# A change to a kernel

A Trainium2 kernel in raw Bass. Each change is traced through the code before it is run; then its result is given, and at the end why.

## The inputs

From the reference program:

~~~python
D_MODEL = 1024
BATCH = 1
SEQ = 1024
DEPTH = 1
HEAD_DIM = 64
N_SB_HEADS = 6
DIL_GROUPS = ((128, 1), (512, 4), (2048, 16))
HG = 2
N_DIL_HEADS = HG * len(DIL_GROUPS)
N_X_HEADS = 4
N_MEM = 256
D_FF = 2816
N_BUCKETS = 32
MAX_DISTANCE = 2048
Q_BLOCK = 128
EPS = 1e-6
N_BRANCH = 3
SB_W = N_SB_HEADS * HEAD_DIM
DIL_W = N_DIL_HEADS * HEAD_DIM
DIL_OUT_W = HG * HEAD_DIM
X_W = N_X_HEADS * HEAD_DIM
IN_COLS = 3 * SB_W + 3 * DIL_W + X_W + N_BRANCH * D_MODEL
kernel_name = "hybrid_gated_stickbreak_dilated_memory_macaron"
_drawn_inputs = setup_inputs
def setup_inputs(seed: int = 0) -> dict:
    key = jax.random.key(seed)
    ks = jax.random.split(key, 24)
    f32 = jnp.float32
    def w(k, shape, fan_in, mult=1.0):
        return jax.random.normal(k, shape, f32) * (mult * fan_in ** -0.5)
    def gain(k, shape):
        return 1.0 + 0.05 * jax.random.normal(k, shape, f32)
    return {
        "x": jax.random.normal(ks[0], (BATCH, SEQ, D_MODEL), f32),
        "mem": jax.random.normal(ks[1], (BATCH, N_MEM, D_MODEL), f32),
        "rel_bias": 0.2 * jax.random.normal(ks[2], (N_BUCKETS, N_DIL_HEADS), f32),
        "ffn1_norm": gain(ks[3], (DEPTH, D_MODEL)),
        "ffn1_w_gu": w(ks[4], (DEPTH, D_MODEL, 2 * D_FF), D_MODEL),
        "ffn1_w_down": w(ks[5], (DEPTH, D_FF, D_MODEL), D_FF),
        "mix_norm": gain(ks[6], (DEPTH, D_MODEL)),
        "mem_norm": gain(ks[7], (DEPTH, D_MODEL)),
        "w_in": w(ks[8], (DEPTH, D_MODEL, IN_COLS), D_MODEL),
        "w_mem_kv": w(ks[9], (DEPTH, D_MODEL, 2 * X_W), D_MODEL),
        "dil_q_gain": gain(ks[10], (DEPTH, HEAD_DIM)),
        "dil_k_gain": gain(ks[11], (DEPTH, HEAD_DIM)),
        "x_q_gain": gain(ks[12], (DEPTH, HEAD_DIM)),
        "x_k_gain": gain(ks[13], (DEPTH, HEAD_DIM)),
        "w_br_sb": w(ks[14], (DEPTH, SB_W, D_MODEL), SB_W),
        "w_br_dil": w(ks[15], (DEPTH, DIL_OUT_W, D_MODEL), DIL_OUT_W),
        "w_br_x": w(ks[16], (DEPTH, X_W, D_MODEL), X_W),
        "w_out": w(ks[17], (DEPTH, D_MODEL, D_MODEL), D_MODEL),
        "ffn2_norm": gain(ks[18], (DEPTH, D_MODEL)),
        "ffn2_w_gu": w(ks[19], (DEPTH, D_MODEL, 2 * D_FF), D_MODEL),
        "ffn2_w_down": w(ks[20], (DEPTH, D_FF, D_MODEL), D_FF),
    }
def setup_inputs(seed=0):
    import zlib
    import numpy as np
    out = dict(_drawn_inputs(seed))
    spreads = {}
    factors = {'rel_bias': 26.037,
     'ffn1_norm': 2.728,
     'mem_norm': 8.0,
     'dil_q_gain': 8.0,
     'dil_k_gain': 8.0,
     'x_q_gain': 8.0,
     'x_k_gain': 8.0,
     'ffn2_norm': 3.089}
    for name, (base, spread) in spreads.items():
        noise = np.random.default_rng([zlib.crc32(name.encode()), seed]).standard_normal(out[name].shape)
        drawn = base * np.exp(spread * noise) if base else spread * noise
        out[name] = jnp.asarray(drawn.astype(out[name].dtype))
    for name, factor in factors.items():
        out[name] = (out[name] * factor).astype(out[name].dtype)
    return out
~~~

## The kernel

This version passes the check below. Parts that the changes do not touch are left out, as marked.

~~~python
from contextlib import ExitStack
import numpy as np
import concourse.bass as bass
from concourse import mybir
P = 128
D = 1024
S = 1024
DT = D // P
FF = 2816
FT = FF // P
MEM = 256
MB = MEM // P
# ... lines 13 to 82 left out
PAIR_STEPS, SB_STEPS = 12, 36
def sb_step(s):
    p, i = divmod(s, PAIR_STEPS)
# ... lines 86 to 91 left out
def chain_first(s):
    return s % PAIR_STEPS in (0, 8)
def chain_last(s):
    return s % PAIR_STEPS in (7, 11)
# ... lines 96 to 98 left out
assert 4 * BESIDE == SB_STEPS
# ... lines 100 to 103 left out
def half_done(s):
    return s // 2 if s % 2 and s >= 0 else None
def is_v(half):
    return half is not None and half // 2 % 3 == 2
def xq_at(s):
    return (s - 28) // 2 if s >= 28 and s % 2 == 0 else None
def is_qk(half):
    return half is not None and half < 12 and half // 2 % 3 < 2
def halves_before(half, kind):
    return sum(kind(i) for i in range(half))
def layer(nc, x, mem, weights, gains, head_gains, rel_bias, consts, onehot, out):
    ctx = ExitStack()
    with ctx:
        base = -(-nc.sbuf_base // 64) * 64
        def at(name, off, shape, dt=F32):
            return nc.alloc_sbuf_tensor_at(name, shape, dt, offset=base + off)
        def sem(name):
            return ctx.enter_context(nc.semaphore(name))
        K = 1024
        XT = 0
        HH, HL = 32 * K, 64 * K
        RAW = 96 * K
        WH, WL = RAW + 4 * K * NRAW, RAW + 4 * K * (NRAW + NW)
        MISC = WL + 4 * K * NW
        AR = MISC + 7936
        xT = at("xT", XT, [P, DT, S])
        h_hi = at("h_hi", HH, [P, DT, S], F32R)
        h_lo = at("h_lo", HL, [P, DT, S], F32R)
        raw = at("raw", RAW, [P, NRAW, 1024])
        w_hi = at("w_hi", WH, [P, NW, 8, P], F32R)
        w_lo = at("w_lo", WL, [P, NW, 8, P], F32R)
        cst = at("cst", MISC, [P, 7, P])
        ident, _, _, ones, head_ones, sb_open, sb_shut = (cst[:, i, :] for i in range(7))
        mkT = at("mkT", MISC + 3584, [P, 2, MEM])
        mv = at("mv", MISC + 3584 + 2048, [P, MB, MEM])
        sm = MISC + 3584 + 4096
        g32 = at("g32", sm, [P, 4, DT])
        small = at("small", sm + 128, [P, 22])
        hg, m_ss, m_rs, x_low, x_den, x_rden = (small[:, i:i + w] for i, w in ((0, 4), (4, MB), (6, MB), (8, 4), (12, 4), (16, 4)))
        eps_d, eps_h = (small[:, i:i + 1] for i in range(20, 22))
        x_nat = at("x_nat", HH, [P, DT, 8, P])
        g_raw = at("g_raw", AR, [P, 4, DT])
        hg_raw = at("hg_raw", AR + 128, [P, 4])
        m_nat = at("m_nat", AR + 8 * K, [P, MB, D])
        m_sq = at("m_sq", AR + 44 * K, [P, D])
        mT = at("mT", AR + 24 * K, [P, DT, MEM])
        oh = at("oh", AR + 56 * K, [33, TOE])
        mT_hi = at("mT_hi", AR + 48 * K, [P, DT, MEM], F32R)
        mT_lo = at("mT_lo", AR + 24 * K, [P, DT, MEM], F32R)
        rel = at("rel", sm + 224, [33, 6])
        toe = at("toe", AR + 62 * K, [2, TOE])
        a_hi = at("a_hi", AR, [P, 2 * GT, S], F32R)
        a_lo = at("a_lo", AR + 16 * K, [P, 2 * GT, S], F32R)
        silu = at("silu", AR + 32 * K, [P, 2, S])
        glu = at("glu", AR + 40 * K, [P, 2, S])
        sq = at("sq", AR + 56 * K, [P, 2, S])
        acc = at("acc", AR + 64 * K, [P, S])
        rB = at("rB", AR + 68 * K, [P, S])
        pr_mem = [at(f"pr_mem{i}", AR + (4 + i) * K, [P, MEM]) for i in range(3)]
        pr_x = [at(f"pr_x{i}", AR + (56 + 4 * i) * K, [P, S]) for i in range(3)]
        sq_full, sq_lo = at("sq_full", XT + 28 * K, [P, S]), at("sq_lo", XT + 28 * K, [P, S], F32R)
        sq_hi = at("sq_hi", AR + 12 * K, [P, S], F32R)
        ones_r, head_r = at("ones_r", MISC + 3 * 512, [P, P], F32R), at("head_r", MISC + 4 * 512, [P, P], F32R)
        acc_hi = [None, at("acc_hi1", AR + 48 * K, [P, S], F32R), at("acc_hi2", AR, [P, S], F32R)]
        acc_lo = at("acc_lo", AR + 64 * K, [P, S], F32R)
        xq_sq_hi, xq_sq_lo = at("xq_sq_hi", AR + 36 * K, [P, 2, 512], F32R), at("xq_sq_lo", AR + 56 * K, [P, S], F32R)
        o_sb = at("o_sb", AR, [P, 3, S])
        o_dil = at("o_dil", AR + 12 * K, [P, S])
        d_or = at("d_or", AR + 12 * K, [P, S])
        o_x = at("o_x", AR + 16 * K, [P, 2, S])
        sb_qk = at("sb_qk", AR + 12 * K, [P, 2, 4, S], F32R)
        sb_v = [at("sb_v0", AR + 44 * K, [P, 8, P]), at("sb_v1", AR + 8 * K, [P, 8, P])]
# ... lines 176 to 182 stand in the diff
        d_pT = at("d_pT", AR + 24 * K, [P, 3, RES])
        d_p = at("d_p", AR + 28 * K + 512, [P, 3, RES])
        d_v2 = at("d_v2", AR + 33 * K, [P, 8, P])
        bias = at("bias", AR + 37 * K, [P, 2, BIAS_W])
        d_on = at("d_on", AR + 46 * K, [P, S])
        d_st = at("d_st", AR + 45 * K, [P, 2, 2, 2, 8])
        d_st0 = at("d_st0", AR + 45 * K + 256, [P, 2, 2, 8])
        d_low = at("d_low", AR + 45 * K + 384, [P, 2, 8])
        d_w = at("d_w", AR + 45 * K + 448, [P, 2, 2, 8])
        d_den = at("d_den", AR + 45 * K + 576, [P, 2, 2, 8])
        d_tot = at("d_tot", AR + 45 * K + 704, [P, 2, 8])
        d_rtot = at("d_rtot", AR + 45 * K + 768, [P, 2, 8])
        d_f = at("d_f", AR + 45 * K + 832, [P, 2, 2, 8])
        d_fB = at("d_fB", XT, [P, 2, S])
        x_q = at("x_q", AR + 48 * K, [P, 2, S])
        xq_kept_sums = at("xq_kept_sums", AR + 40 * K, [P, 2, 512])
        x_p = at("x_p", AR + 24 * K, [P, 4, MEM])
        x_pT = at("x_pT", AR + 28 * K, [P, MB, 512])
        oM_hi = at("oM_hi", AR + 24 * K, [P, BR, S], F32R)
        oM_lo = at("oM_lo", AR, [P, BR, S], F32R)
        gate = at("gate", AR + 50 * K, [P, 4, S])
        gate1 = at("gate1", XT + 8 * K, [P, 2, S])
        merged = at("merged", XT, [P, DT, S])
        x_back = at("x_back", AR + 24 * K, [P, DT, S])
        y_nat = at("y_nat", HH, [P, 8, D])
        ps = ctx.enter_context(nc.psum_tensor("ps", [P, 4, 1024], F32))
        x_keep = nc.dram_tensor("x_keep", (P, DT * S), F32, kind="Internal").ap()
        toe_row = nc.dram_tensor("toe_row", (2, TOE), F32, kind="Internal").ap()
        toe_keep = nc.dram_tensor("toe_keep", (2, P, TOE), F32, kind="Internal").ap()
        d_st_keep = nc.dram_tensor("d_st_keep", (2, 2, S), F32, kind="Internal").ap()
        d_f_keep = nc.dram_tensor("d_f_keep", (2, 2, S), F32, kind="Internal").ap()
        x_in = [sem(f"x_in{i}") for i in range(8)]
        mem_in, ident_in, cst_in, gain_in, hgain_in = (sem(n) for n in ("mem_in", "ident_in", "cst_in", "gain_in", "hgain_in"))
        onehot_in, rel_in = sem("onehot_in"), sem("rel_in")
        x0_in, x0_turned, x0_taken, h0_hi_done = sem("x0_in"), sem("x0_turned"), sem("x0_taken"), sem("h0_hi_done")
        consts_ready = sem("consts_ready")
        gains_ready = sem("gains_ready")
        raw_in = [sem(f"raw_in{i}") for i in range(NRAW)]
        hi_done, split_done, unit_done = sem("hi_done"), sem("split_done"), sem("unit_done")
        toe_done, toe_kept, toe_out, toe_spread = sem("toe_done"), sem("toe_kept"), sem("toe_out"), sem("toe_spread")
        bias_in = [sem("bias_in0"), sem("bias_in1")]
        m_ss_done, m_rs_done, m_scaled = sem("m_ss_done"), sem("m_rs_done"), sem("m_scaled")
        m_turned, mT_done, mT_hi_done, mT_split = sem("m_turned"), sem("mT_done"), sem("mT_hi_done"), sem("mT_split")
        x_turned, xT_done = sem("x_turned"), sem("xT_done")
        sq_done, acc_done, ss_done = sem("sq_done"), sem("acc_done"), sem("ss_done")
        ln_done, rstd_done, newton = sem("ln_done"), sem("rstd_done"), sem("newton")
        h_hi_done, h_ready = sem("h_hi_done"), sem("h_ready")
        gate_scaled, up_scaled, silu_done = sem("gate_scaled"), sem("up_scaled"), sem("silu_done")
        glu_done, a_hi_done, a_ready = sem("glu_done"), sem("a_hi_done"), sem("a_ready")
        down_done, down_added = sem("down_done"), sem("down_added")
        pr_copied, pr_sq_done = sem("pr_copied"), sem("pr_sq_done")
        pr_sq_hi_done, pr_sq_split, ones_ready = sem("pr_sq_hi_done"), sem("pr_sq_split"), sem("ones_ready")
        acc_hi_done, acc_split, xq_square_hi, xq_split = (sem(n) for n in ("acc_hi_done", "acc_split", "xq_square_hi", "xq_split"))
        pr_aux, pr_kept, pr_ln, pr_rstd, pr_newton, pr_final = (
            sem(f"pr_{n}") for n in ("aux", "kept", "ln", "rstd", "newton", "final"))
        x_kept, x_back_in = sem("x_kept"), sem("x_back_in")
        sb_z, sb_abs, sb_exp, sb_ln = sem("sb_z"), sem("sb_abs"), sem("sb_exp"), sem("sb_ln")
        tri_ready, sb_soft, sb_hi, sb_lo = sem("tri_ready"), sem("sb_soft"), sem("sb_hi"), sem("sb_lo")
        sb_exp_masked, sb_z_masked = sem("sb_exp_masked"), sem("sb_z_masked")
        sb_kept, sb_tri, sb_added, sb_rest, sb_a_ready, sb_av, sb_o = (
            sem(f"sb_{n}") for n in ("kept", "tri", "added", "rest", "a_ready", "av", "o"))
        bs_done, bs_copied, bs_turned, bs_v, qk_hi_done, qk_done = (
            sem(n) for n in ("bs_done", "bs_copied", "bs_turned", "bs_v", "qk_hi_done", "qk_done"))
        xq_square, xq_sums, xq_kept, xq_ln, xq_rstd, xq_newton, xq_final = (
            sem(f"xq_{n}") for n in ("square", "sums", "kept", "ln", "rstd", "newton", "final"))
        d_z, d_biased, d_exp, d_turned, d_pT_ready, d_pv, d_taken, d_o = (
            sem(f"d_{n}") for n in ("z", "biased", "exp", "turned", "pT_ready", "pv", "taken", "o"))
        d_st_out, d_st_in, d_f_out, d_f_in = (sem(f"d_{n}") for n in ("st_out", "st_in", "f_out", "f_in"))
        d_lowest, d_gaps, d_weighed, d_dens, d_total, d_inverse, d_factor, d_mixed = (
            sem(f"d_{n}") for n in ("lowest", "gaps", "weighed", "dens", "total", "inverse", "factor", "mixed"))
        xa_z, xa_low, xa_exp, xa_rden, xa_prob = (
            sem(f"xa_{n}") for n in ("z", "low", "exp", "rden", "prob"))
        xa_turned, xa_pT, xa_pv, xa_o = (sem(f"xa_{n}") for n in ("turned", "pT", "pv", "o"))
        o_hi_done, o_split = sem("o_hi_done"), sem("o_split")
        mg_taken, gate_done, gated_sum = sem("mg_taken"), sem("gate_done"), sem("gated_sum")
        br_done = sem("br_done")
        mg_hi_done, mg_split, out_read = sem("mg_hi_done"), sem("mg_split"), sem("out_read")
        x_added = sem("x_added")
        y_turned, y_ready, y_out = sem("y_turned"), sem("y_ready"), sem("y_out")
        early_half = sem("early_half")
        def after(eng, s, value):
            if not isinstance(value, int) or value > 0:
                eng.wait_ge(s, value)
        def at_turn(k, i, step=BODY):
            return k if i is None else step * i + k
        def o_tile(i):
            return o_sb[:, i, :] if i < 3 else o_dil[:, :] if i == 3 else o_x[:, i - 4, :]
        def merged_tile(m):
            return merged[:, (m + 4) % DT, :]
        def gate_tile(m, b):
            return gate1[:, b - 1, :] if m == 1 and b else gate[:, 3 if m == 1 else b, :]
        def v_dil(g):
            return d_v[:, g - 1] if g else d_v2
        def proj_dest(n):
            if n < 2:
                return mkT[:, n, :]
            if n < 4:
                return mv[:, :, (n - 2) * P:(n - 1) * P]
            if n < PR_DIL:
                return pr_x[n - PR_SB][:, :] if n < PR_SB + 2 else sb_v[0][:, :, :]
            if n < PR_DIL + 6:
                return d_qk[:, n - PR_DIL, :]
            return v_dil(n - PR_DIL - 5)[:, :, :]
        def proj_gain(n):
            return 3 if n < 2 else 2 if n < PR_DIL else 0 if n < PR_DIL + 3 else 1
# ... lines 288 to 294 stand in the diff
        def xq_bank(q):
            return beside_bank if q < 3 else ps[:, 0, 0:512]
        def half_of(half):
            b, c = divmod(half, 2)
            return b, slice(512 * c, 512 * c + 512)
        def qk_tile(half, low):
            b, cols = half_of(half)
            return sb_qk[:, (1 + b // 3) % 2, 2 * (b % 3) + low, cols]
        def rests_before(s):
            return s - chains_before(s)
        def bank(i):
            return ps[:, i // 2, (i % 2) * 512:(i % 2) * 512 + 512]
        def by_residue(a):
            return a.rearrange("q (p e r) -> q r e p", e=2, r=4)
        def from_residue(a):
            return a.rearrange("q (r e p) -> q p e r", r=4, e=2)
        def in_slots(a):
            return a.rearrange("q (r e p) -> q r e p", r=4, e=2)
        def is_residue(n):
            return n >= PR_DIL and ((n - PR_DIL) % 3 > 0 or n >= PR_DIL + 6)
        def d_block(n):
            return n % 2, n % 16 // 2, n >= 16
        def d_width(n):
            head, i, residue = d_block(n)
            return RES if residue else NAT if i else P
        def d_bias(n):
            head, i, residue = d_block(n)
            a = i % 2 * RES if residue else BIAS_W - d_width(n)
            return bias[:, head, a:a + d_width(n)]
        def d_stat(kind, n):
            head, i, residue = d_block(n)
            c = i % 2 * 4 + i // 2 if residue else i
            return d_st[:, kind, 0 if residue else 1, head, c:c + 1]
        def d_group(q):
            c = q % 2 * 512
            return ps[:, 3, c:c + 512], (d_on if q < 2 else d_or)[:, c:c + 512]
        block = ctx.enter_context(nc.Block())
        @block.sync
        def _(sp):
            sp.dma_start(x_nat[:, 0, 0:4], x[0:512, 0:P].rearrange("(b p) c -> p b c", p=P)).then_inc(x0_in, 16)
            sp.dma_start(x_nat[:, 0, 4:8], x[512:S, 0:P].rearrange("(b p) c -> p b c", p=P)).then_inc(x_in[0], 16)
            sp.dma_start(raw[:, 0, :], weights[0]).then_inc(raw_in[0], 16)
            for k in range(1, DT):
                sp.dma_start(x_nat[:, k], x[:, k * P:(k + 1) * P].rearrange("(b p) c -> p b c", p=P)).then_inc(x_in[k], 16)
                if k < NRAW:
                    sp.dma_start(raw[:, k, :], weights[k]).then_inc(raw_in[k], 16)
            sp.dma_start(m_nat[:], mem.rearrange("(b p) d -> p b d", p=P)).then_inc(mem_in, 16)
            sp.dma_start(cst[:, 1:7, :], consts[:, 1:7, :]).then_inc(cst_in, 16)
            sp.dma_start(hg_raw[:], head_gains).then_inc(hgain_in, 16)
            with sp.Fori(1, UNITS // NRAW) as i:
                for r in range(NRAW):
                    sp.wait_ge(split_done, NRAW * i + r - NRAW + 1)
                    sp.dma_start(raw[:, r, :], weights[bass.ds(NRAW * i + r, 1)].rearrange("a p n -> p (a n)")
                                 ).then_inc(raw_in[r], 16)
            for m in range(DT - 1):
                sp.wait_ge(y_ready, m + 1)
                sp.dma_start(out[:, m * P:(m + 1) * P].rearrange("(b p) c -> p b c", p=P),
                             y_nat[:, :, m * P:(m + 1) * P]).then_inc(y_out, 16)
            for half in range(2):
                sp.wait_ge(y_ready, DT + half)
                sp.dma_start(out[half * 512:half * 512 + 512, D - P:D].rearrange("(b p) c -> p b c", p=P),
                             y_nat[:, 4 * half:4 * half + 4, D - P:D]).then_inc(y_out, 16)
            sp.wait_ge(y_out, 16 * (DT + 1))
        @block.gpsimd
        def _(pool):
# ... lines 360 to 384 left out
            for s in range(SB_STEPS):
                if on_edge(s):
                    sb_mask(s)
                if xq_at(s) is not None:
                    xq_square_split(xq_at(s))
# ... lines 390 to 418 left out
        def _(act):
            def split_hi(k, i=None):
                if i is None and k >= UNITS:
                    return
                act.wait_ge(raw_in[k % NRAW], 16 * (at_turn(k // NRAW, i, BODY // NRAW) + 1))
                after(act, unit_done, at_turn(k, i) - NW + 1)
# ... lines 425 to 463 left out
            def proj_square(n):
                kind, w = PROJ[n]
                pr_sq, pr_rs, pr_vT = pr_mem if n < PR_SB else pr_x
                if kind == "norm" and n >= PR_DIL:
                    act.wait_ge(pr_copied, n + 1)
                    after(act, pr_kept, kept_before(n))
                    nc.scalar.activation(sq_full[:], proj_dest(n), ACT.Square).then_inc(pr_sq_done, 1)
                    nc.scalar.activation(sq_hi[:], proj_dest(n), ACT.Square).then_inc(pr_sq_hi_done, 1)
                elif kind == "norm":
                    act.wait_ge(pr_copied, n + 1)
                    after(act, pr_final, aux_before(n))
# ... lines 475 to 509 left out
            def memory_square(b):
                act.wait_ge(mem_in, 16)
                after(act, m_ss_done, b)
# ... lines 513 to 520 left out
                    nc.scalar.activation(h_hi[:, 0, 512:S], xT[:, 0, 512:S], ACT.Copy, scale=g32[:, 0, 0:1]).then_inc(h_hi_done, 1)
                    split_hi(1)
                else:
                    act.wait_ge(xT_done, k + 1)
                    gain_hi(k, 0)
                square(0, k)
                if k in (4, 5):
                    memory_square(k - 4)
                if k == 5:
                    act.wait_ge(m_ss_done, MB)
                    act.wait_ge(consts_ready, 2)
                    nc.scalar.activation(m_rs[:], m_ss[:], ACT.Ln, bias=eps_d[:, 0:1]).then_inc(m_rs_done, 1)
                    act.wait_ge(m_rs_done, 1)
                    nc.scalar.activation(m_rs[:], m_rs[:], ACT.Exp, scale=-0.5).then_inc(m_rs_done, 1)
                if k == 6:
                    act.wait_ge(m_rs_done, 2)
                    for b in range(MB):
                        nc.scalar.activation(m_nat[:, b, :], m_nat[:, b, :], ACT.Copy, scale=m_rs[:, b:b + 1]).then_inc(m_scaled, 1)
            split_hi(2)
            for k in range(DT):
                act.wait_ge(mT_done, k + 1)
                nc.scalar.activation(mT_hi[:, k, :], mT[:, k, :], ACT.Copy).then_inc(mT_hi_done, 1)
            split_hi(3)
            rstd(0)
            proj_square(0)
            split_hi(4)
            split_hi(5)
            proj_rstd(0)
            proj_square(1)
            split_hi(6)
            proj_rstd(1)
            silu_tile(0)
            act.dma_start(oh[:], onehot).then_inc(onehot_in, 16)
            split_hi(7)
            split_hi(8)
            silu_tile(1)
            split_hi(9)
            act.wait_ge(toe_kept, 2)
            act.dma_start(toe_row[:, :], toe[:, :]).then_inc(toe_out, 16)
            ffn(0, U_LOOP1 - 2 * GT)
            act.preload_act_table_set("natural_log_exp_and_others")
            act.wait_ge(toe_out, 16)
            for hh in range(2):
                act.dma_start(toe_keep[hh], toe_row[hh:hh + 1, :].to_broadcast([P, TOE])).then_inc(toe_spread, 16)
            for k in range(DT):
                act.wait_ge(down_added, DT * (NGRP - 1) + k + 1)
                gain_hi(k, 1)
                square(1, k)
            split_hi(U_SB - 1 + AHEAD)
            sums_hi(1)
            act.wait_ge(h_ready, 16)
            act.wait_ge(sq_done, 16)
            act.dma_start(x_keep[:, :], xT[:, :, :].rearrange("p k s -> p (k s)")).then_inc(x_kept, 16)
            rstd(1)
            def d_evacuate(n):
                w = d_width(n)
                act.wait_ge(d_turned, n + 1)
                after(act, d_pv, n - 2)
                nc.scalar.activation(d_pT[:, n % 3, 0:w], bank(2 + n % 2)[:, 0:w], ACT.Copy).then_inc(d_pT_ready, 1)
            def sb_explog(s):
                l, z = sb_l[:, s % 2, :, sb_step(s)[3]:], sb_scores_of(s)[:, :, sb_step(s)[3]:]
                act.wait_ge(sb_z, s + 1)
                after(act, sb_lo, s - 1)
# ... lines 584 to 590 stand in the diff
                    act.wait_ge(sb_exp_masked, edges_before(s) + 1)
                nc.scalar.activation(l, l, ACT.Ln, bias=1.0).then_inc(sb_ln, 1)
            def sb_weights(s):
                a = sb_weights_of(s)[:, :, sb_step(s)[3]:]
                act.wait_ge(sb_added, s + 1)
                nc.scalar.activation(a, a, ACT.Exp).then_inc(sb_a_ready, 1)
            def qk_hi(half):
                b, cols = half_of(half)
                act.wait_ge(bs_copied, half + 1)
                nc.scalar.activation(qk_tile(half, 0), pr_x[b % 3][:, cols], ACT.Copy).then_inc(qk_hi_done, 1)
            def xq_squares(q):
                b, cols = half_of(12 + q)
                act.wait_ge(bs_copied, 12 + q + 1)
                after(act, xq_final, q - 1)
                nc.scalar.activation(pr_x[0][:, cols], x_q[:, b - 6, cols], ACT.Square).then_inc(xq_square, 1)
                nc.scalar.activation(xq_sq_hi[:, q % 2, :], x_q[:, b - 6, cols], ACT.Square).then_inc(xq_square_hi, 1)
            def xq_factor(q):
                cols = half_of(q)[1]
                act.wait_ge(xq_kept, q + 1)
                after(act, xq_final, q - 1)
                nc.scalar.activation(pr_x[1][:, cols], xq_kept_sums[:, q % 2, :], ACT.Ln, bias=eps_h[:, 0:1]).then_inc(xq_ln, 1)
                act.wait_ge(xq_ln, q + 1)
                nc.scalar.activation(pr_x[1][:, cols], pr_x[1][:, cols], ACT.Exp, scale=-0.5).then_inc(xq_rstd, 1)
                act.wait_ge(xq_rstd, 2 * q + 1)
                nc.scalar.activation(pr_x[0][:, cols], pr_x[1][:, cols], ACT.Square).then_inc(xq_rstd, 1)
            projections(PR_SB, PR_DIL)
            act.wait_ge(x_kept, 16)
            sb_explog(0)
            sb_explog(1)
            for s in range(SB_STEPS):
                if s:
                    sb_weights(s - 1)
                if s + 2 < SB_STEPS:
                    sb_explog(s + 2)
                if is_qk(half_done(s - 1)):
                    qk_hi(half_done(s - 1))
                if s % 4 == 2:
                    split_hi(beside_unit(s // 4) + AHEAD)
                if xq_at(s + 2) is not None and s + 2 < SB_STEPS:
                    xq_squares(xq_at(s + 2))
                if xq_at(s) is not None:
                    xq_factor(xq_at(s))
            sb_weights(SB_STEPS - 1)
            def x_exp(n):
                act.wait_ge(xa_low, n + 1)
                after(act, xa_turned, 2 * n)
                for b in range(4):
                    nc.scalar.activation(x_p[:, b, :], ps[:, 0, b * MEM:(b + 1) * MEM], ACT.Exp, bias=x_low[:, b:b + 1], scale=-1.0,
                                         accum_out=x_den[:, b:b + 1]).then_inc(xa_exp, 1)
            x_exp(0)
            for n in range(9):
                p = PR_DIL + n
                if n == 1:
                    act.wait_ge(xq_final, 4)
                if n:
                    proj_square(p - 1)
                if n < 8:
                    split_hi(proj_unit(p) + AHEAD)
                if n < 8:
                    for b in range(MB):
                        act.wait_ge(xa_turned, 2 * n + b + 1)
                        after(act, xa_pv, n)
                        nc.scalar.activation(x_pT[:, b, :], ps[:, 1, 512 * b:512 * b + 512], ACT.Copy).then_inc(xa_pT, 1)
# ... lines 654 to 728 left out
        def _(dve):
            def split_lo(k, i=None):
                if i is None and k >= UNITS:
# ... lines 732 to 752 left out
            def ffn_gate(k, t, i=None):
                count = at_turn(t, i, 2 * GT)
                dve.wait_ge(unit_done, at_turn(k, i) + 1)
                after(dve, glu_done, count - 1)
                nc.vector.tensor_tensor(silu[:, t % 2, :], ps[:, 0, :], rB[:], ALU.mult).then_inc(gate_scaled, 1)
            def ffn_up(k, t, i=None):
                count = at_turn(t, i, 2 * GT)
                dve.wait_ge(unit_done, at_turn(k, i) + 1)
                after(dve, a_ready, count - 1)
# ... lines 762 to 821 left out
            def proj_copy(n):
# ... lines 823 to 826 left out
                if kind == "turn":
                    after(dve, pr_aux, aux_before(n))
# ... lines 829 to 971 left out
            def sb_out(s):
                p, c, j, a = sb_step(s)
                dve.wait_ge(sb_av, s + 1)
# ... lines 975 to 992 left out
            def v_out(half):
                b, cols = half_of(half)
                c = half % 2
                dve.wait_ge(bs_turned, halves_before(half + 1, is_v))
# ... lines 997 to 999 left out
            def xq_keep(q):
                dve.wait_ge(xq_sums, q + 1)
                after(dve, xq_newton, 3 * q - 5)
# ... lines 1003 to 1019 left out
            for s in range(SB_STEPS):
                if s:
                    sb_add(s - 1)
                if is_v(half_done(s - 1)):
                    v_out(half_done(s - 1))
                if xq_at(s) is not None:
                    xq_keep(xq_at(s))
                if xq_at(s - 2) in (0, 1):
                    xq_scale(xq_at(s - 2))
                if s + 1 < SB_STEPS:
# ... lines 1030 to 1032 left out
                if is_qk(half_done(s - 1)):
                    qk_lo(half_done(s - 1))
                if s and chain_last(s - 1):
                    sb_out(s - 1)
                if half_done(s) is not None:
                    beside_copy(half_done(s))
            sb_add(SB_STEPS - 1)
# ... lines 1040 to 1042 left out
            sb_out(SB_STEPS - 1)
# ... lines 1044 to 1075 left out
            for n in range(DN):
# ... lines 1077 to 1081 left out
                after(dve, d_turned, n - 2)
# ... lines 1083 to 1145 left out
            for at_, i in enumerate((0, 1, 2, 4, 5)):
# ... lines 1147 to 1158 left out
            for m in range(2, DT):
# ... lines 1160 to 1163 left out
                for i, b in enumerate(BR_TURN):
# ... lines 1165 to 1186 left out
        def _(pe):
            def mm(o, a, b, start, stop):
                return pe.matmul(o, a, b, start=start, stop=stop, skip_group_check=True)
            def product(pair, slot, hi, lo, width, tiles=DT, w0=0, there=None, k0=0, k1=None, read=None, to=0):
                halves = [(c, min(c + 512, width)) for c in range(0, width, 512)]
                for k in range(k0, tiles if k1 is None else k1):
# ... lines 1193 to 1200 left out
                    if read is not None and k < tiles - 1:
# ... lines 1202 to 1228 left out
            def gate_or_up(part, k, t, i=None):
                pe.wait_ge(split_done, at_turn(k, i) + 1)
                after(pe, (gate_scaled, up_scaled)[part], at_turn(t, i, 2 * GT))
                product(part, k % NW, hh, hl, S).then_inc(unit_done, 1)
            def gate_or_up_part(part, k, t, k0, k1):
                if k0 == 0:
                    pe.wait_ge(hi_done, k + 1)
                    after(pe, (gate_scaled, up_scaled)[part], t)
# ... lines 1237 to 1254 left out
            def down(g, k, slot, i=None, finish=None):
# ... lines 1256 to 1259 left out
                for m in range(DT):
                    pair = 2 + m % 2
                    if m >= 2 or i is None:
# ... lines 1263 to 1319 left out
            def proj(n, hi, lo, there=None, k0=0, k1=DT):
                kind, w = PROJ[n]
                if k0 == 0:
                    pe.wait_ge(split_done, proj_unit(n) + 1)
                    if n < PR_DIL:
                        if n == PR_DIL - 1:
                            pe.wait_ge(newton, 4)
                        else:
                            after(pe, pr_copied, n - 1)
                    else:
                        pe.wait_ge(pr_copied, n if n == PR_DIL else n - 1)
                        after(pe, pr_kept, kept_before(n - 1))
# ... lines 1332 to 1339 left out
            def proj_aux(n):
# ... lines 1341 to 1354 left out
                if kind != "copy" and n < PR_DIL:
                    after(pe, pr_final, a)
# ... lines 1357 to 1365 left out
            def turn_x(k):
                pe.wait_ge(x_in[k], 16)
                after(pe, xT_done, k - 1)
# ... lines 1369 to 1442 left out
            def sb_scores(s):
                p, c, j, a = sb_step(s)
                after(pe, sb_kept, s - 1)
                if s % PAIR_STEPS == 0:
                    pe.wait_ge(qk_done, 2 + 4 * p)
                for i, (k, q) in enumerate(((2, 0), (2, 1), (3, 0))):
                    for h in range(2):
                        r = h * HD
                        last = mm(ps[:, s % 2, 512 * h + a:512 * h + 512], sb_qk[r:r + HD, p % 2, k, j * P:(j + 1) * P],
                                  sb_qk[r:r + HD, p % 2, q, 512 * c + a:512 * c + 512], i == 0, i == 2)
                last.then_inc(sb_z, 1)
            def sb_within(s):
                a = sb_step(s)[3]
                if chain_first(s):
                    after(pe, sb_added, s)
# ... lines 1458 to 1464 left out
            def sb_carry(s):
                a = sb_step(s)[3]
                if chain_last(s):
                    return
                pe.wait_ge(sb_added, s + 1)
                for part in (sp_hi, sp_lo):
                    for h in range(2):
                        last = mm(carry(h)[:, a:], tri[:, 1, :], part[:, s % 2, h, a:], False, True)
                last.then_inc(sb_rest, 1)
            def sb_values(s):
                p, c, j, a = sb_step(s)
                if chain_first(s):
                    after(pe, sb_o, chains_before(s))
                if s % PAIR_STEPS == 0 and p:
                    pe.wait_ge(bs_v, 2 * p)
                pe.wait_ge(sb_a_ready, s + 1)
                for h in range(2):
                    r = h * HD
                    last = mm(sb_out_bank[r:r + HD, a:], sb_v[p % 2][:, j, r:r + HD], sb_weights_of(s)[:, h, a:], chain_first(s), j == 0)
                last.then_inc(sb_av, 1)
            def beside(s, i, j):
                half = beside_half(s)
                b, cols = half_of(half)
                u, k0 = beside_unit(b), 4 * (s % 2) + i
                if k0 == 0:
                    if half % 2 == 0:
                        pe.wait_ge(split_done, u + 1)
                    after(pe, bs_copied, half)
                    if half and is_v(half - 1):
                        pe.wait_ge(bs_v, halves_before(half, is_v))
                    if xq_at(s) is not None:
                        pe.wait_ge(xq_kept, xq_at(s) + 1)
                for k in range(k0, k0 + j - i):
                    mm(beside_bank, w_hi[:, u % NW, k, :], hh(k)[:, cols], k == 0, False)
                    mm(beside_bank, w_hi[:, u % NW, k, :], hl(k)[:, cols], False, False)
                    last = mm(beside_bank, w_lo[:, u % NW, k, :], hh(k)[:, cols], False, k == DT - 1)
                if k == DT - 1:
                    last.then_inc(unit_done if half % 2 else bs_done, 1)
            def v_turn(half):
                c = half % 2
                pe.wait_ge(bs_copied, half + 1)
                for b in range(4):
                    last = pe.transpose(beside_bank[:, b * P:(b + 1) * P], pr_x[2][:, 512 * c + b * P:512 * c + (b + 1) * P], ident)
                last.then_inc(bs_turned, 1)
            def xq_sum(q):
                pe.wait_ge(xq_square, q + 1)
                if q < 3:
                    pe.wait_ge(bs_copied, 14 + q)
                else:
                    pe.wait_ge(sb_kept, SB_STEPS - 1)
                pe.wait_ge(xq_split, q + 1)
                mm(xq_bank(q), head_r[:], xq_sq_hi[:, q % 2, :], True, False)
                mm(xq_bank(q), head_r[:], xq_sq_lo[:, half_of(q)[1]], False, True).then_inc(xq_sums, 1)
            proj(PR_SB, hh, hl)
            proj(PR_SB + 1, hh, hl, k1=1)
            norm_sum(1)
            proj(PR_SB + 1, hh, hl, k0=1)
            proj(PR_SB + 2, hh, hl)
            def x_scores(n):
                pair, quarter = divmod(n, 4)
                after(pe, xa_exp, 4 * n)
                if n % 2 == 0:
                    pe.wait_ge(xq_final, n // 2 + 1)
                for b in (0, 2, 1, 3):
                    r, q0 = b // 2 * HD, (2 * quarter + b % 2) * P
                    last = mm(ps[:, 0, b * MEM:(b + 1) * MEM], x_q[r:r + HD, pair, q0:q0 + P], mkT[r:r + HD, pair, :], True, True)
                last.then_inc(xa_z, 1)
            pe.wait_ge(tri_ready, 1)
            pe.wait_ge(pr_copied, PR_SB + 2)
# ... lines 1534 to 1558 stand in the diff
            pe.wait_ge(xq_kept, 4)
            x_scores(0)
            v_turn(2 * BESIDE - 1)
            def x_turn(n):
                pe.wait_ge(xa_prob, n + 1)
                after(pe, xa_pT, 2 * n)
                after(pe, xa_o, n)
                for mb in range(MB):
                    for b in range(4):
                        last = pe.transpose(ps[:, 1, mb * 512 + b * P:mb * 512 + (b + 1) * P], x_p[:, b, mb * P:(mb + 1) * P], ident)
                    last.then_inc(xa_turned, 1)
            def x_values(n):
                for mb in range(MB):
                    pe.wait_ge(xa_pT, 2 * n + mb + 1)
                    for head in range(2):
                        r, c = head * HD, n // 4 * P + head * HD
                        last = mm(bank(2)[r:r + HD, 0:256], mv[:, mb, c:c + HD], x_pT[:, mb, 256 * head:256 * head + 256],
                                  mb == 0, mb == MB - 1)
                last.then_inc(xa_pv, 1)
            def d_scores(n):
                _, i, residue = d_block(n)
                own, other = slice(i * P, (i + 1) * P), slice(i // 2 * 2 * P, (i // 2 * 2 + 2) * P)
                after(pe, d_biased, n)
                for head in range(2):
                    r = head * HD
                    if residue:
                        mm(bank(head)[:, 0:P], d_qk[r:r + HD, 2, own], d_qk[r:r + HD, 5, own], True, True)
                    else:
                        mm(bank(head)[:, 0:d_width(n)], d_qk[r:r + HD, 0, own],
                           d_qk[r:r + HD, 3, max(i - 1, 0) * P:(i + 1) * P], True, True).then_inc(d_z, 1)
                if residue:
                    for head in range(2):
                        r = head * HD
                        mm(bank(head)[:, P:RES], d_qk[r:r + HD, 1, own], d_qk[r:r + HD, 4, other], True, True).then_inc(d_z, 1)
            pe.wait_ge(sb_added, SB_STEPS)
            for n in range(8):
                if n == 1:
                    pe.wait_ge(sb_o, 6)
# ... lines 1597 to 1602 stand in the diff
                    x_scores(n + 1)
                proj(PR_DIL + n, hh, hl, k0=DT // 2, k1=DT - 2)
                if n:
                    proj_aux(PR_DIL + n - 1)
                x_values(n)
                proj(PR_DIL + n, hh, hl, k0=DT - 2)
            pe.wait_ge(xa_exp, 32)
            pe.wait_ge(pr_final, aux_before(PR_DIL + 6))
            d_scores(0)
            def d_turn(n):
                pe.wait_ge(d_exp, n + 1)
                after(pe, d_pT_ready, n - 1)
                for i in range(d_width(n) // P):
                    last = pe.transpose(bank(2 + n % 2)[:, i * P:(i + 1) * P], d_p[:, n % 3, i * P:(i + 1) * P], ident)
                last.then_inc(d_turned, 1)
            def d_values(n):
                _, i, residue = d_block(n)
                pe.wait_ge(d_pT_ready, n + 2)
                if n >= 16 and n % 8 == 0:
                    pe.wait_ge(d_taken, n // 8 - 1)
                held = ((2, i), (1, i // 2 * 2), (1, i // 2 * 2 + 1)) if residue else [(0, kb) for kb in range(max(i - 1, 0), i + 1)]
                for j, (g, kb) in enumerate(held):
                    for head in range(2):
                        r = head * HD
                        last = mm(ps[r:r + HD, 3, i * P:(i + 1) * P], v_dil(g)[:, kb, r:r + HD],
                                  d_pT[:, (n + head) % 3, j * P:(j + 1) * P], j == 0, j == len(held) - 1)
                        if j == len(held) - 1:
                            last.then_inc(d_pv, 1)
            def gate_part(m, b, k0=0, k1=DT):
                u = merge_unit(m, b)
                if k0 == 0:
                    pe.wait_ge(split_done, u + 1)
                    after(pe, mg_taken, merge_free(m, b))
                last = product(merge_pair(m, b), u % NW, hh, hl, S, k0=k0, k1=k1)
                if k1 == DT:
                    last.then_inc(unit_done, 1)
            def fill(n):
                m, b = MERGE[n // 8]
                gate_part(m, b, n % 8, n % 8 + 1)
            pe.wait_ge(pr_final, aux_before(PR_DIL + 7))
            fill(0)
            proj_aux(PR_DIL + 7)
            pe.wait_ge(xa_o, 8)
            for n in range(DN):
                if n % 2 == 0 and n + 2 < DN:
                    d_scores(n + 2)
                if n == 2:
                    pe.wait_ge(pr_final, aux_before(len(PROJ)))
                if n % 2 == 0 and n:
                    d_values(n - 2)
                d_turn(n)
                if n:
                    fill(n)
            d_values(DN - 2)
            def branches(m):
                u = merge_unit(m, 3)
                pe.wait_ge(split_done, u + 1)
                for b in BR_TURN:
                    if m == 0 and b == 1:
                        pe.wait_ge(d_taken, 4)
                    after(pe, mg_taken, merge_free(m, 3 + b))
                    if m == 0:
                        pe.wait_ge(o_split, BR if b == 1 else BR - 1)
# ... lines 1666 to 1735 left out
    for at, unit in zip(U_MEM, mem_units):
# ... lines 1737 to 1770 left out
~~~

## The check

Each version is built for the chip and then run in the instruction-level simulator with its race detector on. The run must end, and the outputs must be finite and agree with the reference within bounds. A version can fail by a data race, a semaphore race, a deadlock, NaN or inf, wrong values, a read of memory that it has not written, or a refusal by the build. The simulator fills memory that was never written with NaN and refuses most reads of bytes that still belong to an earlier tile.

## Change 1, to the kernel above

~~~diff
--- before.py
+++ after.py
@@ -176,7 +176,9 @@
         sb_l = at("sb_l", XT, [P, 2, 2, 512])
         sp_hi = at("sp_hi", XT + 8 * K, [P, 2, 2, 512], F32R)
         sp_lo = at("sp_lo", XT + 16 * K, [P, 2, 2, 512], F32R)
-        sb_a = [at(f"sb_a{i}", o, [P, 2, 512]) for i, o in enumerate((XT + 24 * K, XT + 28 * K, AR + 48 * K, AR + 28 * K))]
+        sb_a = [at(f"sb_a{i}", o, [P, 2, 512])
+                for i, o in enumerate((XT + 24 * K, XT + 28 * K, AR + 48 * K, AR + 52 * K, AR + 28 * K, AR + 32 * K))]
+        sb_a_end = at("sb_a_end", AR + 14 * K, [P, 2, S])[:, :, 0:512]
         tri = at("tri", MISC + 512, [P, 2, P], F32R)
         d_qk = at("d_qk", XT, [P, 6, S])
         d_v = at("d_v", XT + 24 * K, [P, 2, 8, P])
@@ -288,7 +290,9 @@
         def sb_scores_of(s):
             return ps[:, s % 2, :].rearrange("p (h c) -> p h c", h=2)
         def sb_weights_of(s):
-            return sb_a[3 if s % 3 == 2 and s >= 2 * PAIR_STEPS else s % 3]
+            if s == SB_STEPS - 1:
+                return sb_a_end
+            return sb_a[s % 4 + (2 if s % 4 > 1 and s >= 2 * PAIR_STEPS else 0)]
         def carry(h):
             return ps[:, 2, 512 * h:512 * h + 512]
         sb_out_bank, beside_bank = ps[:, 3, 0:512], ps[:, 3, 512:1024]
@@ -584,7 +588,7 @@
                 nc.scalar.activation(l, z, ACT.Abs).then_inc(sb_abs, 1)
                 act.wait_ge(sb_abs, s + 1)
                 nc.scalar.activation(l, l, ACT.Exp, scale=-1.0).then_inc(sb_exp, 1)
-                after(act, sb_av, s - 2)
+                after(act, sb_av, s - 3)
                 nc.scalar.activation(sb_weights_of(s)[:, :, sb_step(s)[3]:], z, ACT.Copy).then_inc(sb_kept, 1)
                 act.wait_ge(sb_exp, s + 1)
                 if on_edge(s):
@@ -1534,25 +1538,25 @@
             sb_scores(0)
             sb_scores(1)
             proj_aux(PR_SB + 2)
-            beside(0, 0, 4)
+            beside(0, 0, 3)
             for s in range(SB_STEPS):
-                early = 0 if not s or is_v(half_done(s - 1)) or xq_at(s) is not None else 2
-                if early:
-                    beside(s, 0, early)
-                if s + 2 < SB_STEPS:
+                odd = s % 2
+                if not odd and s + 2 < SB_STEPS:
                     sb_scores(s + 2)
+                    sb_scores(s + 3)
+                if not odd and s:
+                    sb_values(s - 2)
+                    sb_values(s - 1)
                 if is_v(half_done(s - 1)):
                     v_turn(half_done(s - 1))
                 if xq_at(s) is not None:
                     xq_sum(xq_at(s))
-                if s and not early:
+                if odd:
+                    beside(s, -1, 2)
+                if s:
                     sb_carry(s - 1)
                 if s:
-                    sb_values(s - 1)
-                if early:
-                    sb_carry(s - 1)
-                if s:
-                    beside(s, early, 4)
+                    beside(s, 2 if odd else 0, 4 if odd else 3)
                 else:
                     pe.wait_ge(pr_final, aux_before(PR_DIL))
                 sb_within(s)
@@ -1597,6 +1601,7 @@
                     pe.wait_ge(bs_v, 6)
                 proj(PR_DIL + n, hh, hl, k1=DT // 2)
                 if n == 0:
+                    sb_values(SB_STEPS - 2)
                     sb_values(SB_STEPS - 1)
                 x_turn(n)
                 if n < 7:
~~~

### Trace

1. Hunks in order.
- Allocations: `sb_a` goes from four to six [P,2,512] buffers at XT+24K, XT+28K, AR+48K, AR+52K, AR+28K, AR+32K. New `sb_a_end` is an 8K tensor at AR+14K; its view uses bytes 14–16K and 18–20K.
- `sb_weights_of`: slot s%4, shifted by 2 for s%4 in 2,3 once s>=24; s=35 uses `sb_a_end`.
- ACT: the wait before the copy is `sb_av` s-3 instead of s-2.
- PE loop: scores are issued in pairs on even s, values in pairs on even s, and beside work is cut 3/3/2.
- Tail: `sb_values(34)` moves beside `sb_values(35)` in projection 0.

2. Beside coverage. `k0 = 4 * (s % 2) + i`, and the count is j-i. Before the loop, `beside(0, 0, 3)` does k=0,1,2. s=1: `beside(1,-1,2)` gives k0=3, so 3,4,5; then `beside(1,2,4)` gives 6,7. s=2: `beside(2,0,3)` gives 0,1,2. s=35: 3,4,5, then 6,7. Each k occurs once, and the increment on k==7 remains. The entry waits fire only at k0==0, always on even s, after `v_turn` and `xq_sum`. `beside_half` is left out, but the old split already used s%2 the same way.

3. Score banks. At even s, `sb_scores(s+3)` overwrites bank (s+1)%2 and waits `sb_kept` >= s+2, so the copy of step s+1 is complete. Abs precedes it on ACT and is followed by `sb_abs` wait. At s=0, score 3 needs kept 2, from `sb_explog(1)` before the ACT loop. At s=32, scores 34 and 35 are issued; s=34 issues none. Total `sb_z` is 36. Score 12 is at PE s=10 and score 24 at s=22, as before, with their `qk_done` waits.

4. Do the paired scores and values cycle with ACT? PE even s needs `sb_explog(s+1)`, which is ACT step s-1. That needs `sb_z` s+2 (scores from PE s-2), `sb_lo` s, and `sb_av` s-2, supplied by `sb_values(s-3)` at PE s-2. All lie earlier. `sb_explog(s+2)` at ACT s needs `sb_av` s-1, from `sb_values(s-2)` at PE s, which wants `sb_a_ready` s-1 from ACT step s-1. `sb_values(s-1)` wants `sb_weights(s-1)`, the first item of ACT step s, fed by `sb_add(s-1)` after `sb_within(s-1)` at PE s-1. Nothing there waits for later PE work. With s=10: explog(11) needs av 8 (values 7 at PE 8); explog(12) needs av 9 (values 8 at PE 10). Closed on the printed waits.

5. DVE side. Chain ends are 7, 11, 19, 23, 31, 35. `sb_out(7)` is in DVE step 8 and needs av 8, from PE 8. The next chain's `sb_values(8)` at PE 10 waits `sb_o` 1, already available from DVE 8. `sb_values(12)` at PE 14 wants `bs_v` 2; v halves 4 and 5 turn at PE 10 and 12. `v_out` at even s wants the turn, now behind `sb_values(s-1)`, whose only DVE source is `sb_add(s-1)`, earlier in that DVE step. No cycle.

6. Carry order. Even s: carry, then beside; odd s: beside 3–5, carry, beside 6–7. `sb_carry(s-1)` still waits `sb_added` s and precedes `sb_within(s)`. The readers of `sp_hi` and `sp_lo` on PE keep their order. The split's own reuse wait is left out.

7. Rotation. Slot reuse distance is four: the copy for s follows `sb_av` >= s-3, thus values s-4 complete. That matches the changed constant. For s=26 the buffer is new (AR+28K) and for s=27 AR+32K; these lie in `sb_qk` buffer 1 (28–44K), last read by score 23. The copy for 26 waits `sb_z` 27, later on the in-order PE. Closed.

8. AR+52K: s=3,7,...,23. `mT_hi` covers 48–56K, but its use is in the memory projections, well before score 3's `sb_z`. `x_q` covers 48–56K: half 12 is copied at DVE 25 after PE 25 finishes that half, while values 22 and 23 are at PE 24. Half 14, which touches 52K, is later still. No overlap in time.

9. Would AR+32K (32–36K) meet `d_v2` at 33–37K? Its last use is s=31, read at PE 32. If the last v halves 16/17 go to `d_v2` (destination lines left out), the first turn is at PE 34. `xq_sq_hi` begins at 36K, and is clear. s=35 would have met `d_v2`, and has its own buffer.

10. `sb_a_end`, bytes 14–16K and 18–20K. These are columns 512–1023 of `sb_qk[:,0,0]` and `[:,0,1]`, pair 2's q. The copy for 35 waits `sb_z` 36, after the last score that reads q. The pair-2 q writes were complete before score 24 through `qk_done`. Then the consumers: `sb_values(35)` in PE projection 0. Next writers: `sq_hi` (12–16K) by `proj_square(PR_DIL)` waits `pr_copied` for a projection finished after those values. `o_x` pair 0 (16–20K) is written only from x_values, issued after them. `o_dil` comes later. All ordered through PE completion. The Trainium skill's tensor engine page says matmuls start and complete in program order, so a later PE increment covers these earlier reads.

11. Is the moved `sb_values(34)` safe? It reads AR+28K; `x_pT` shares 28–32K and its first write waits `xa_turned` 1, from `x_turn(0)` behind both values. `x_p` is at 24–28K, disjoint. ACT's largest `sb_av` wait is 32 (explog 35), met by values 31 at PE 32. DVE's only printed wait beyond is `sb_out(35)`, av 36, as before. The out bank accumulates 32..35 with start only at 32; value 35 already followed the first half of projection 0 there, so value 34 meets no new kind of neighbour.

12. `xq_sum(3)` at s=34 writes ps[:,0,0:512] after `sb_kept` 35, and score 34 is the last in bank 0 before it. Scores 36 and 37 do not exist. `x_scores(0)` waits `xq_kept` 4. Closed.

13. Operands: the new views are fp32 SBUF with aligned offsets; slices `[:, :, a:]` and `[:, h, a:]` fit both forms. `sb_a_end` starts at partition 0 and stays in its tensor. Every buffer is written by the ACT copy over columns a: before the mask uses part of that range and add, exp and matmul use all of it.

14. Weighing: no fault was found. The riskiest access is the copy into `sb_a_end` over pair 2's q data, closed by `act.wait_ge(sb_z, s + 1)` with s=35. Residual risk lies in omitted lines of DVE 1040–1042 and the pool mask. The forecast is a pass.

Verdict before the run: it passes the check (chance of passing: 87 in 100).

### Result

The version passed the check. It also gave the right result on a Trainium2 chip.

## Why change 1 passed

A near version failed with a data race:

~~~text
RaceCondition: Single-core race (core 0)
WRITE(d_v2_115) without proper synchronization with prior op WRITE(sb_a5_109) which is Pool instruction #73, but this WRITE is only synchronized with Pool instructions through #72.
Prior Instruction I-351 :  PL TensorTensor wait:S[sb_kept]>=36 out=[dt.float32@sb_a5_109_set:[[1024, 128], [512, 2], [1, 128]]] in=[dt.float32@sb_a5_109_set:[[1024, 128], [512, 2], [1, 128]], dt.float32@cst_55_set+768:[[896, 128], [0, 2], [1, 128]]] op=AluOpType.add  update:S[sb_z_masked]++1
[cut]
~~~

From that version to this one:

~~~diff
--- before.py
+++ after.py
@@ -179,4 +179,5 @@
         sb_a = [at(f"sb_a{i}", o, [P, 2, 512])
                 for i, o in enumerate((XT + 24 * K, XT + 28 * K, AR + 48 * K, AR + 52 * K, AR + 28 * K, AR + 32 * K))]
+        sb_a_end = at("sb_a_end", AR + 14 * K, [P, 2, S])[:, :, 0:512]
         tri = at("tri", MISC + 512, [P, 2, P], F32R)
         d_qk = at("d_qk", XT, [P, 6, S])
@@ -290,4 +291,6 @@
             return ps[:, s % 2, :].rearrange("p (h c) -> p h c", h=2)
         def sb_weights_of(s):
+            if s == SB_STEPS - 1:
+                return sb_a_end
             return sb_a[s % 4 + (2 if s % 4 > 1 and s >= 2 * PAIR_STEPS else 0)]
         def carry(h):
~~~

The easiest break was the last weights buffer. Without a special case, s=35 gives 35 % 4 + 2 = 5, so `sb_a[5]` at AR+32K, bytes 32K to 36K. `d_v2` at AR+33K shares 33K to 36K.

The near version's message names that pair: the write of `d_v2` was ordered only with Pool instructions through #72. Pool #73, the add into `sb_a5` that waits `sb_kept` >= 36 (step 35), was left open. The rule comes from the message: a write over shared bytes must be ordered after the earlier write. `v_out` prints only a wait on `bs_turned`. The `d_v2` writer is likely one of the `v_out` calls for halves 16 and 17; its destination line is left out.

`if s == SB_STEPS - 1: return sb_a_end` moves step 35 to bytes 14K to 16K and 18K to 20K. They held columns 512 to 1023 of pair 2's two q tiles. `act.wait_ge(sb_z, s + 1)`, 36 here, puts the copy after the last score. The next writers found, `sq_hi` and `o_x`, follow `sb_values(35)` on PE.

Slot 5 is now used only by s=27 and s=31. `sb_values(31)` is issued at PE s=32, before the first late turn at s=34, so the uses of slot 5 come before that turn; the run, which reported no race, agrees.

The trace in hindsight. The forecast was right. Step 9 decided it: slot 5 ends at s=31, the first late v turn is at PE 34, and "s=35 would have met `d_v2`, and has its own buffer". The near version's race confirms that overlap. Step 10 closed the new buffer's own bytes.



Step 9 rested on a guess that halves 16 and 17 go to `d_v2`; the message shows that a write of `d_v2` was unordered with the step 35 Pool add, but does not name the half. Steps 2 and 6 leaned on left-out lines, `beside_half` and the split's reuse wait. Step 14's doubt about the Pool mask and the omitted DVE lines is settled for this version by the passing run.

To carry over. When a rotation gains slots in reused memory, find the last step that lands in each slot and compare its bytes with the next phase's tensors. Check that the next writer's wait covers every engine that wrote the slot, a Pool mask included.
